# A change to a kernel

A Trainium2 kernel in raw Bass. Each change is traced through the code before it is run; then its result is given, and at the end why.

## The inputs

From the reference program:

~~~python
D_MODEL = 1024
BATCH = 1
SEQ = 256
DEPTH = 2
CHUNK = 64
N_A_LAYERS = DEPTH // 2
N_B_LAYERS = DEPTH - N_A_LAYERS
HEAD_DIM = 64
N_HEADS_A = D_MODEL // HEAD_DIM
N_HEADS_B = D_MODEL // HEAD_DIM
N_KV_HEADS_B = 4
GROUP_B = N_HEADS_B // N_KV_HEADS_B
WINDOW = 128
WINDOW_CHUNKS = WINDOW // CHUNK
Q_BLOCK = 128
D_FF = 2816
RMS_EPS = 1e-6
MACARON_WEIGHT = 0.5
N_NORMS = 6
kernel_name = "yoco_fox_swa_sink_macaron"
_drawn_inputs = setup_inputs
def setup_inputs(seed: int = 0) -> dict:
    key = jax.random.key(seed)
    ks = jax.random.split(key, 16)
    D, F = D_MODEL, D_FF
    hd_a = N_HEADS_A * HEAD_DIM
    hd_b = N_HEADS_B * HEAD_DIM
    kv_b = N_KV_HEADS_B * HEAD_DIM
    nrm = lambda k, shape, fan_in: jax.random.normal(k, shape, jnp.float32) * fan_in ** -0.5
    return {
        "x": jax.random.normal(ks[0], (BATCH, SEQ, D), jnp.float32),
        "ffn_w_gate": nrm(ks[1], (DEPTH, 2, D, F), D),
        "ffn_w_up": nrm(ks[2], (DEPTH, 2, D, F), D),
        "ffn_w_down": nrm(ks[3], (DEPTH, 2, F, D), F),
        "norm_g": 1.0 + 0.05 * jax.random.normal(ks[4], (DEPTH, N_NORMS, D), jnp.float32),
        "a_w_in": nrm(ks[5], (N_A_LAYERS, D, 3 * hd_a + N_HEADS_A), D),
        "a_b_f": jax.random.uniform(ks[6], (N_A_LAYERS, N_HEADS_A), jnp.float32, 1.0, 6.0),
        "a_w_o": nrm(ks[7], (N_A_LAYERS, hd_a, D), hd_a),
        "kv_norm_g": 1.0 + 0.05 * jax.random.normal(ks[8], (D,), jnp.float32),
        "b_w_kv": nrm(ks[9], (D, 2 * kv_b), D),
        "b_w_q": nrm(ks[10], (N_B_LAYERS, D, hd_b), D),
        "b_sinks": 0.5 * jax.random.normal(ks[11], (N_B_LAYERS, N_HEADS_B), jnp.float32),
        "b_w_o": nrm(ks[12], (N_B_LAYERS, hd_b, D), hd_b),
    }
def setup_inputs(seed=0):
    import zlib
    import numpy as np
    out = dict(_drawn_inputs(seed))
    spreads = {}
    factors = {}
    for name, (base, spread) in spreads.items():
        noise = np.random.default_rng([zlib.crc32(name.encode()), seed]).standard_normal(out[name].shape)
        drawn = base * np.exp(spread * noise) if base else spread * noise
        out[name] = __import__('jax').numpy.asarray(drawn.astype(out[name].dtype))
    for name, factor in factors.items():
        out[name] = (out[name] * factor).astype(out[name].dtype)
    return out
~~~

## The kernel

This version passes the check below. Parts that the changes do not touch are left out, as marked.

~~~python
from contextlib import ExitStack
import numpy as np
import concourse.bass as bass
from concourse import mybir
F32 = mybir.dt.float32
F32R = mybir.dt.float32r
ALU = mybir.AluOpType
ACT = mybir.ActivationFunctionType
AX = mybir.AxisListType
P = 128
NB = 2
D = 1024
DC = D // P
F = 2816
FC = 256
STEPS = F // FC
DH = 64
H = D // DH
PAIRS = H // 2
KVH = 4
COLS = 512
RING = 3
DMAS = 2
EPS = 1e-6
SEG = 3 * P
MASKED = -1.0e38
FAR = 1.0e38
GAINS = 3
GU = (0, 1)
HT = 2
Y = 4
SC = (0, 1)
PTB = (2, 3)
OT = 4
CB = 6
V0_BANKS = (2, 3)
FIRST_ROWS = (5, 6)
Q1_BANKS = (7, 6)
ROWS = (5, 7)
def constants():
    k, s = np.arange(P)[:, None], np.arange(P)[None, :]
    ident = np.eye(P)
    tri = k <= s
    diag = np.where(s <= k, 0.0, MASKED)
    causal = np.concatenate([diag, np.zeros((P, P)), diag], 1)
    q0, q1, keys = k, k + P, np.arange(2 * P)[None, :]
    def band(q, key):
        near = (key // 64 <= q // 64) & (key // 64 >= q // 64 - 1)
        return np.where(near, np.abs(q - key), FAR)
    dist = np.concatenate([band(q0, keys[:, :P]), band(q1, keys)], 1)
    return np.concatenate([ident, tri, np.ones((P, P)), causal, dist], 1).astype(np.float32)
def trunk(nc, x_in, w_gate, w_up, w_down, norm_g, a_w_in, a_b_f, a_w_o, kv_norm_g, b_w_kv, b_w_q,
          b_sinks, b_w_o, tables, out):
    ctx = ExitStack()
    with ctx:
        def sb(name, shape, dt=F32):
            return ctx.enter_context(nc.sbuf_tensor(name, shape, dt))
        def sem(name):
            return ctx.enter_context(nc.semaphore(name))
# ... lines 60 to 71 left out
        ht_last_lo = sb("ht_last_lo", [P, 2, NB * P], F32R)
        zeros = sb("zeros", [P, COLS], F32R)
        rows = sb("rows", [P, NB, COLS])
        silu = rows[:, 0, :].rearrange("p (t f) -> p t f", t=NB)
# ... lines 76 to 81 left out
        decay = sb("decay", [P, 2, SEG])
        table = sb("table", [P, 3 * P + 2 * SEG])
        ident, tri, ones = table[:, 0:P], table[:, P:2 * P], table[:, 2 * P:3 * P]
        tri_ones = table[:, P:3 * P]
        causal, dist = table[:, 3 * P:3 * P + SEG], table[:, 3 * P + SEG:]
        wf_raw = sb("wf_raw", [P, DC, H])
        wf_hi = sb("wf_hi", [P, DC, P], F32R)
        wf_lo = sb("wf_lo", [P, DC, P], F32R)
        f_rows = sb("f_rows", [H, NB * P])
        fz = sb("fz", [P, 4, NB, H])
        logf = sb("logf", [P, NB, H])
        c_tok = sb("c_tok", [P, NB, H])
        c_t = sb("c_t", [H, NB * P])
        bf = sb("bf", [P, H])
        sinks = sb("sinks", [P, H])
        half_power = sb("half_power", [P, 1])
        unread = sb("unread", [P, 8])
        ss_y = sb("ss_y", [P, NB, 2])
        ss_x = sb("ss_x", [P, NB])
        r_y = sb("r_y", [P, NB])
        r_x = sb("r_x", [P, NB])
        r_tmp = sb("r_tmp", [P, 2, NB])
        mx = sb("mx", [P, 2, 2, NB])
        neg_mx = sb("neg_mx", [P, 2, 2, NB])
        sums = sb("sums", [P, 2, 2, NB])
# ... lines 107 to 109 left out
        ps = ctx.enter_context(nc.psum_tensor("ps", [P, 8, 512], F32))
        raw_landed = [sem(f"raw_landed{i}") for i in range(RING)]
        hi_ready, lo_ready, unit_used = sem("hi_ready"), sem("lo_ready"), sem("unit_used")
        hi_half_ready, lo_half_ready = sem("hi_half_ready"), sem("lo_half_ready")
        x_landed = [sem(f"x_landed{t}") for t in range(NB)]
        gain_landed = [sem(f"gain_landed{i}") for i in range(GAINS)]
        ident_landed, table_landed, small_landed = sem("ident_landed"), sem("table_landed"), sem("small_landed")
        out_done = sem("out_done")
        zeros_ready, wf_hi_ready, wf_ready = sem("zeros_ready"), sem("wf_hi_ready"), sem("wf_ready")
        pool_step, dve_step, act_step = sem("pool_step"), sem("dve_step"), sem("act_step")
        sq_y_ready, r_y_ready, sq_x_ready, r_x_ready = (sem("sq_y_ready"), sem("r_y_ready"), sem("sq_x_ready"),
                                                        sem("r_x_ready"))
        x_ready, xg_ready, xt_raw = sem("x_ready"), sem("xg_ready"), sem("xt_raw")
        xt_hi_ready, xt_ready = sem("xt_hi_ready"), sem("xt_ready")
        gu0_ready, silu_ready, hid_ready, ht_raw = (sem("gu0_ready"), sem("silu_ready"), sem("hid_ready"),
                                                    sem("ht_raw"))
        ht_hi_ready, ht_ready, y0_ready = sem("ht_hi_ready"), sem("ht_ready"), sem("y0_ready")
        f_raw, f_rows_ready, f_t_raw, fz_ready, fe_ready = (sem("f_raw"), sem("f_rows_ready"), sem("f_t_raw"),
                                                            sem("fz_ready"), sem("fe_ready"))
        logf_ready, c_raw, c_ready = sem("logf_ready"), sem("c_raw"), sem("c_ready")
        rows_act, rows_dve, rows_t = sem("rows_act"), sem("rows_dve"), sem("rows_t")
        heads_act, heads_dve = sem("heads_act"), sem("heads_dve")
        cb_raw, decay_ready, sc_raw, logits_done = (sem("cb_raw"), sem("decay_ready"), sem("sc_raw"),
                                                    sem("logits_done"))
        neg_mx_ready, exp_ready, probs_ready = sem("neg_mx_ready"), sem("exp_ready"), sem("probs_ready")
        pt_raw, pt_ready, ot_raw, ot_hi_ready, ot_ready = (sem("pt_raw"), sem("pt_ready"), sem("ot_raw"),
                                                           sem("ot_hi_ready"), sem("ot_ready"))
        N_FFN, N_FOX, N_KV, N_SWA = 3 * STEPS, 16, 2, 8
        U_FFN0 = 0
        U_FOX = U_FFN0 + N_FFN
        U_FFN1 = U_FOX + N_FOX
        U_KV = U_FFN1 + N_FFN
        U_FFN2 = U_KV + N_KV
        U_SWA = U_FFN2 + N_FFN
        U_FFN3 = U_SWA + N_SWA
        U_FFN = [U_FFN0, U_FFN1, U_FFN2, U_FFN3]
        QK = [0, 4, 6, 10]
        V = [2, 8]
        F_OUT, S_OUT = 12, 4
        ROW_ORDER = ["qk0", "v0", "qk1", "qk2", "v1", "qk3", "kv", "q0", "q1"]
        TURN_ORDER = ["qk0", "qk1", "qk2", "qk3", "kv", "q0", "q1"]
        FFN_PREP = [0, 2, 4, 6]
        P_FOX, P_KV, P_SWA = 1, 3, 5
        VERSION = [0, 1, 2, 3, 3, 4, 5]
        GAIN_ROWS = [(0, 0), (0, 1), (0, 2), (0, 3), (0, 4), (0, 5), None, (1, 0), (1, 1), (1, 2), (1, 3), (1, 4),
                     (1, 5)]
        PRE = [0, 2, 4, 6, 7, 9, 11]
        POST = [1, 3, 5, 8, 10, 12]
        BOUNDARY = {1: 0, 2: 1, 3: 2, 5: 3, 6: 4}
        SUBLAYERS = len(POST)
        WEIGHT = [4.0, 1.0, 4.0, 4.0, 1.0, 4.0]
        QS = 2 * NB
        def made(order, name):
            return order.index(name) + 1
        def ot_bank(pair):
            last = pair % PAIRS - (PAIRS - 2)
            return OT if last < 0 else SC[last]
        def turn_banks(name):
            return PTB if name == "q0" else ROWS
        def looped(i):
            return not isinstance(i, int)
# ... lines 171 to 173 left out
            def load_gain(m):
                before = m - GAINS
                if before >= 0 and before in PRE:
                    sp.wait_ge(xg_ready, QS * (PRE.index(before) + 1))
                elif before >= 0:
                    sp.wait_ge(x_ready, QS * (POST.index(before) + 1))
                row = GAIN_ROWS[m]
                src = kv_norm_g if row is None else norm_g[row[0], row[1]]
                sp.dma_start(gains[:, m % GAINS, :], src.partition_broadcast(P)).then_inc(gain_landed[m % GAINS], 16)
            def load(u, pieces, i=0):
                if u >= RING or looped(i):
                    sp.wait_ge(lo_ready, u - RING + 1 + 3 * i)
                for dst, src in pieces:
                    sp.dma_start(dst, src).then_inc(raw_landed[u % RING], 16)
            def columns(u, w, cols, half):
                width = COLS // len(cols)
                load(u, [(w_raw[:, u % RING, :, n * width:(n + 1) * width],
                          w[half * 4 * P:(half + 1) * 4 * P, col:col + width].rearrange("(k p) n -> p k n", p=P))
                         for n, col in enumerate(cols)])
            def gate_up(u, l, j, half, step, i=0):
                rws = slice(half * 4 * P, (half + 1) * 4 * P)
                cols = bass.ds(step * FC, FC)
                load(u, [(w_raw[:, u % RING, :, n * FC:(n + 1) * FC],
                          w[l, j, rws, cols].rearrange("(k p) f -> p k f", p=P))
                         for n, w in enumerate((w_gate, w_up))], i)
            def down(u, l, j, step, i=0):
                load(u, [(w_raw[:, u % RING, 2 * n:2 * n + 2, :].rearrange("p a b -> p (a b)"),
                          w_down[l, j, bass.ds(step * FC + n * P, P), :]) for n in range(2)], i)
            def load_x(t):
                sp.dma_start(x[:, t, :], x_in[0, t * P:(t + 1) * P, :]).then_inc(x_landed[t], 16)
            def ffn(f, next_gains):
                l, j, u = f // 2, f % 2, U_FFN[f]
                gate_up(u, l, j, 0, 0)
                if f == 0:
                    load_x(1)
                gate_up(u + 1, l, j, 1, 0)
                gate_up(u + 2, l, j, 0, 1)
                gate_up(u + 3, l, j, 1, 1)
                down(u + 4, l, j, 0)
                for m in next_gains:
                    load_gain(m)
                with sp.Fori(1, STEPS - 1) as i:
                    gate_up(u + 2, l, j, 0, i + 1, i)
                    gate_up(u + 3, l, j, 1, i + 1, i)
                    down(u + 4, l, j, i, i)
                down(u + 32, l, j, STEPS - 1)
            def output_projection(u, w):
                for n in range(4):
                    col = COLS * (1 - n % 2)
                    columns(u + n, w, [col, col + COLS // 2], n // 2)
# ... lines 224 to 252 left out
        def _(pool):
            steps = [0]
            def chained(ins):
                steps[0] += 1
                ins.then_inc(pool_step, 1)
                pool.wait_ge(pool_step, steps[0])
            def reciprocal_rms(sums_of, dst, ready, n):
                t = n % NB
                chained(sums_of(r_tmp[:, n % 2, t:t + 1]))
                nc.gpsimd.tensor_tensor(dst[:, t:t + 1], r_tmp[:, n % 2, t:t + 1], half_power[:, :],
                                        ALU.pow).then_inc(ready, 1)
            def rms_y(b, t):
                pool.wait_ge(sq_y_ready, QS * b + 2 * t + 2)
                reciprocal_rms(lambda dst: nc.gpsimd.tensor_scalar(dst, ss_y[:, t, 0:1], ss_y[:, t, 1:2],
                                                                   WEIGHT[b] * EPS, ALU.add, ALU.add),
                               r_y, r_y_ready, NB * b + t)
            def rms_x(version, t):
                pool.wait_ge(sq_x_ready, NB * version + t + 1)
                reciprocal_rms(lambda dst: nc.gpsimd.tensor_scalar(dst, ss_x[:, t:t + 1], 1.0 / D, EPS, ALU.mult,
                                                                   ALU.add),
                               r_x, r_x_ready, NB * version + t)
            chained(nc.gpsimd.memset(half_power[:, :], -0.5))
            nc.gpsimd.memset(zeros[:, :].bitcast(F32), 0.0).then_inc(zeros_ready, 1)
            nc.gpsimd.memset(wf_hi[:, :, :].bitcast(F32), 0.0).then_inc(zeros_ready, 1)
            nc.gpsimd.memset(wf_lo[:, :, :].bitcast(F32), 0.0).then_inc(zeros_ready, 1)
            for v in range(SUBLAYERS + 1):
                for t in range(NB if v else 0):
# ... lines 280 to 283 left out
        def _(act):
            act.dma_start(table[:, 0:P], tables[:, 0:P]).then_inc(ident_landed, 16)
            tables_loaded = [0]
            def load_table(func):
                n = tables_loaded[0]
                tables_loaded[0] += 1
                nc.scalar.activation(unread[:, n:n + 1], half_power[:, :], func)
            def split(u, i=0):
                act.wait_ge(raw_landed[u % RING], DMAS * 16 * (u // RING + 1) + DMAS * 16 * i)
                if u >= RING or looped(i):
                    act.wait_ge(unit_used, u - RING + 1 + 3 * i)
                nc.scalar.activation(w_hi[:, u % RING], w_raw[:, u % RING], ACT.Copy).then_inc(hi_ready, 1)
            def split_in_halves(u):
                act.wait_ge(raw_landed[u], DMAS * 16)
                nc.scalar.activation(w_hi[:, u, 0:2], w_raw[:, u, 0:2], ACT.Copy).then_inc(hi_half_ready, 1)
                nc.scalar.activation(w_hi[:, u, 2:4], w_raw[:, u, 2:4], ACT.Copy).then_inc(hi_ready, 1)
            squared = []
            def square(src, dst, ready, value, scale=1.0):
                if squared:
                    act.wait_ge(*squared[-1])
                squared.append((ready, value))
                nc.scalar.activation(squares[:, 0:src.shape[-1]], src, ACT.Square, scale=scale,
                                     accum_out=dst).then_inc(ready, 1)
            def square_y(b, t, half):
                square(ps[:, Y + 2 * t + half, :], ss_y[:, t, half:half + 1], sq_y_ready,
                       QS * b + 2 * t + half + 1, scale=float(np.sqrt(WEIGHT[b] / D)))
            def square_x(version):
                for t in range(NB):
                    if version == 0:
                        act.wait_ge(x_landed[t], 16)
                    else:
                        act.wait_ge(x_ready, QS * (version - 1) + 2 * t + 2)
                    square(x[:, t, :], ss_x[:, t:t + 1], sq_x_ready, NB * version + t + 1)
            def xt_part(k, t, half):
                n = 2 * t + half
                act.wait_ge(xt_raw, QS * k + n + 1)
                nc.scalar.activation(xt_hi[:, k % 2, 4 * half:4 * half + 4, t * P:(t + 1) * P],
                                     ps[:, n, :].rearrange("p (c t) -> p c t", t=P),
                                     ACT.Copy).then_inc(xt_hi_ready, 1)
            def boundary(b, last_unit, k):
                act.wait_ge(y0_ready, b + 1)
                square_y(b, 0, 0)
                square_y(b, 0, 1)
                if k is not None:
                    split(last_unit + 2)
                    xt_part(k, 0, 0)
                act.wait_ge(unit_used, last_unit + 1)
                square_y(b, 1, 0)
                if k is not None:
                    xt_part(k, 0, 1)
                square_y(b, 1, 1)
                if k is not None:
                    split(last_unit + 3)
                    xt_part(k, 1, 0)
                    xt_part(k, 1, 1)
                    square_x(VERSION[k])
            def silu_step(f, u, n, i=0, first=False):
                for t in range(NB):
                    if t == 0:
                        act.wait_ge(gu0_ready, n + 1 + i)
                    else:
                        act.wait_ge(unit_used, u + 1 + 3 * i)
                    if first:
                        act.wait_ge(r_x_ready, NB * VERSION[FFN_PREP[f]] + t + 1)
                    if n > 0 or looped(i):
                        act.wait_ge(hid_ready, NB * (n + i) - NB + t + 1)
                    nc.scalar.activation(silu[:, t, :], ps[:, GU[t], 0:FC], ACT.Silu,
                                         scale=r_x[:, t:t + 1]).then_inc(silu_ready, 1)
            def ht_part(n, i=0, dst=ht_hi):
                act.wait_ge(ht_raw, n + 1 + i)
                nc.scalar.activation(dst[:, :, :], ps[:, HT, :].rearrange("p (c t) -> p c t", c=2),
                                     ACT.Copy).then_inc(ht_hi_ready, 1)
            def ffn(f):
                u, n = U_FFN[f], STEPS * f
                silu_step(f, u + 1, n, first=True)
                split(u + 3)
                ht_part(n)
                split(u + 4)
                with act.Fori(1, STEPS - 1) as i:
                    split(u + 2, i)
                    silu_step(f, u, n, i)
                    split(u + 3, i)
                    ht_part(n, i)
                    split(u + 4, i)
                split(u + 32)
                silu_step(f, u + 30, n + STEPS - 1)
                if f < 3:
                    split(u + 33)
                ht_part(n + STEPS - 1, dst=ht_last_hi)
            def rows_out(last_unit, dst, bank=ROWS[0]):
                act.wait_ge(unit_used, last_unit + 1)
                act.wait_ge(r_x_ready, NB * VERSION[P_FOX if last_unit < U_FFN1 else P_SWA] + NB)
                nc.scalar.activation(dst, ps[:, bank, :], ACT.Copy, scale=r_x[:, 0:1]).then_inc(rows_act, 1)
            def heads_out(name, dst, scale):
                act.wait_ge(rows_t, made(TURN_ORDER, name))
                nc.scalar.activation(dst, ps[:, turn_banks(name)[0], :].rearrange("p (c t) -> p c t", c=2), ACT.Copy,
                                     scale=scale).then_inc(heads_act, 1)
            def exps(pair):
                b, s, windowed = pair % 2, pair % 3, pair >= PAIRS
                act.wait_ge(neg_mx_ready, pair + 1)
                for j in range(2):
                    for t, cols in enumerate((slice(0, P), slice(P, SEG))):
                        last = nc.scalar.activation(probs[:, s, j, cols], probs[:, s, j, cols], ACT.Exp,
                                                    bias=neg_mx[:, b, j, t:t + 1], accum_out=sums[:, b, j, t:t + 1])
                if windowed:
                    last = nc.scalar.activation(sink_e[:, b], sink_d[:, b], ACT.Exp)
                last.then_inc(exp_ready, 1)
            def probs_t_out(pair):
                act.wait_ge(pt_raw, pair + 1)
                if pair >= 2:
                    act.wait_ge(ot_raw, pair - 1)
                for j in range(2):
                    last = nc.scalar.activation(probs_t[:, pair % 2, j, :], ps[:, PTB[j], 0:SEG], ACT.Copy)
                last.then_inc(pt_ready, 1)
            def ot_part(pair):
                act.wait_ge(ot_raw, pair + 1)
                nc.scalar.activation(xt_hi[:, 0, pair % PAIRS, :], ps[:, ot_bank(pair), 0:NB * P], ACT.Copy)\
                  .then_inc(ot_hi_ready, 1)
            def qk_rows_out(g):
                rows_out(U_FOX + QK[g] + 1, rows[:, 0, :], bank=(ROWS if g else FIRST_ROWS)[0])
            def q_out(g):
                heads_out(f"qk{g}", q_t[:, 2 * g:2 * g + 2, :], DH ** -0.5)
# ... lines 406 to 412 left out
            split_in_halves(1)
            square_x(0)
            split(2)
            act.dma_start(table[:, P:], tables[:, P:]).then_inc(table_landed, 16)
            act.dma_start(wf_raw[:, :, :], a_w_in[0, :, 3 * D:3 * D + H].rearrange("(k p) h -> p k h", p=P))\
               .then_inc(small_landed, 16)
            act.dma_start(bf[:, :], a_b_f[0].partition_broadcast(P)).then_inc(small_landed, 16)
            act.dma_start(sinks[:, :], b_sinks[0].partition_broadcast(P)).then_inc(small_landed, 16)
            ffn(0)
            U = U_FOX
            act.wait_ge(small_landed, 48)
            act.wait_ge(zeros_ready, 3)
            nc.scalar.activation(wf_hi[:, :, 0:H], wf_raw[:, :, :], ACT.Copy).then_inc(wf_hi_ready, 1)
            boundary(0, U - 1, P_FOX)
            qk_rows_out(0)
            split(U + 3)
            act.wait_ge(f_raw, 1)
            nc.scalar.activation(f_rows[:, :], ps[0:H, 0, 0:NB * P], ACT.Copy).then_inc(f_rows_ready, 1)
            q_out(0)
            split(U + 4)
            act.wait_ge(fz_ready, 1)
            nc.scalar.activation(fz[:, 2], fz[:, 1], ACT.Exp).then_inc(act_step, 1)
            act.wait_ge(act_step, 1)
            nc.scalar.activation(fz[:, 3], fz[:, 2], ACT.Ln, bias=1.0).then_inc(fe_ready, 1)
            split(U + 5)
            act.wait_ge(c_raw, 1)
            nc.scalar.activation(c_t[:, :], ps[0:H, 1, 0:NB * P], ACT.Copy)
            nc.scalar.activation(c_tok[:, :, :], ps[:, 1, NB * P:NB * P + NB * H].rearrange("p (t h) -> p t h", h=H),
                                 ACT.Copy).then_inc(c_ready, 1)
            load_table(ACT.Exp)
            rows_out(U + V[0] + 1, v_rows[:, 0, 0:COLS], bank=V0_BANKS[0])
            split(U + 6)
            exps(0)
            probs_t_out(0)
            split(U + 7)
            exps(1)
            qk_rows_out(1)
            ot_part(0)
            q_out(1)
# ... lines 452 to 505 left out
            U = U_SWA
# ... lines 507 to 536 left out
        def _(dve):
            steps = [0]
            def chained(ins):
                steps[0] += 1
                ins.then_inc(dve_step, 1)
                dve.wait_ge(dve_step, steps[0])
            def split(u, i=0):
                dve.wait_ge(hi_ready, u + 1 + 3 * i)
                nc.vector.tensor_tensor(w_lo[:, u % RING], w_raw[:, u % RING], w_hi[:, u % RING].bitcast(F32),
                                        ALU.subtract).then_inc(lo_ready, 1)
            def split_half(u, n):
                part = (slice(None), u % RING, slice(2 * n, 2 * n + 2))
                if n == 0 and u < 2:
                    dve.wait_ge(hi_half_ready, u + 1)
                else:
                    dve.wait_ge(hi_ready, u + 1)
                nc.vector.tensor_tensor(w_lo[part], w_raw[part], w_hi[part].bitcast(F32),
                                        ALU.subtract).then_inc(lo_ready if n else lo_half_ready, 1)
            def gain(m, half):
                dve.wait_ge(gain_landed[m % GAINS], 16 * (m // GAINS + 1))
                return gains[:, m % GAINS, half * COLS:(half + 1) * COLS]
            def pregain(k, t, half):
                cols = slice(half * COLS, (half + 1) * COLS)
                nc.vector.tensor_tensor(xg[:, t, cols], x[:, t, cols], gain(PRE[k], half), ALU.mult)\
                  .then_inc(xg_ready, 1)
            def output_times_gain(b, t, half):
                dve.wait_ge(sq_y_ready, QS * b + 2 * t + half + 1)
                steps[0] += 1
                nc.vector.tensor_tensor(xg[:, t, half * COLS:(half + 1) * COLS], ps[:, Y + 2 * t + half, :],
                                        gain(POST[b], half), ALU.mult).then_inc(dve_step, 1)
                return steps[0]
            def residual(b, t, half, step):
                cols = slice(half * COLS, (half + 1) * COLS)
                dve.wait_ge(r_y_ready, NB * b + t + 1)
                dve.wait_ge(dve_step, step)
                nc.vector.scalar_tensor_tensor(out=x[:, t, cols], in0=xg[:, t, cols], scalar=r_y[:, t:t + 1],
                                               in1=x[:, t, cols], op0=ALU.mult, op1=ALU.add).then_inc(x_ready, 1)
            def next_gain(b, k, t, half):
                dve.wait_ge(x_ready, QS * b + 2 * t + half + 1)
                pregain(k, t, half)
            def xt_part(k, t, half):
                n = 2 * t + half
                dve.wait_ge(xt_hi_ready, QS * k + n + 1)
                cols = (slice(None), k % 2, slice(4 * half, 4 * half + 4), slice(t * P, (t + 1) * P))
                nc.vector.tensor_tensor(xt_lo[cols], ps[:, n, :].rearrange("p (c t) -> p c t", t=P),
                                        xt_hi[cols].bitcast(F32), ALU.subtract).then_inc(xt_ready, 1)
            def boundary(b, last_unit, k):
                scaled = [output_times_gain(b, 0, half) for half in range(2)]
                for half in range(2):
                    residual(b, 0, half, scaled[half])
                    next_gain(b, k, 0, half)
                xt_part(k, 0, 0)
                scaled = [output_times_gain(b, 1, 0)]
                xt_part(k, 0, 1)
                split_half(last_unit + 2, 0)
                residual(b, 1, 0, scaled[0])
                next_gain(b, k, 1, 0)
                split_half(last_unit + 2, 1)
                xt_part(k, 1, 0)
                scaled.append(output_times_gain(b, 1, 1))
                residual(b, 1, 1, scaled[1])
                next_gain(b, k, 1, 1)
                xt_part(k, 1, 1)
            def hid_step(n, i=0):
                for t in range(NB):
                    dve.wait_ge(silu_ready, NB * n + t + 1 + NB * i)
                    if n > 0 or looped(i):
                        dve.wait_ge(ht_raw, n + i)
                    nc.vector.scalar_tensor_tensor(out=hid[:, t, :], in0=ps[:, GU[t], FC:2 * FC],
                                                   scalar=r_x[:, t:t + 1], in1=silu[:, t, :], op0=ALU.mult,
                                                   op1=ALU.mult).then_inc(hid_ready, 1)
            def ht_part(n, i=0, hi=ht_hi, lo=ht_lo):
                dve.wait_ge(ht_hi_ready, n + 1 + i)
                nc.vector.tensor_tensor(lo[:, :, :], ps[:, HT, :].rearrange("p (c t) -> p c t", c=2),
                                        hi[:, :, :].bitcast(F32), ALU.subtract).then_inc(ht_ready, 1)
            def ffn(f):
                u, n = U_FFN[f], STEPS * f
                hid_step(n)
                split(u + 3)
                ht_part(n)
                split(u + 4)
                with dve.Fori(1, STEPS - 1) as i:
                    split(u + 2, i)
                    hid_step(n, i)
                    split(u + 3, i)
                    ht_part(n, i)
                    split(u + 4, i)
                split(u + 32)
                hid_step(n + STEPS - 1)
                ht_part(n + STEPS - 1, hi=ht_last_hi, lo=ht_last_lo)
                if f < 3:
                    split(u + 33)
            def rows_out(last_unit, dst, bank=ROWS[1]):
                dve.wait_ge(unit_used, last_unit + 1)
                dve.wait_ge(r_x_ready, NB * VERSION[P_FOX if last_unit < U_FFN1 else P_SWA] + NB)
                nc.vector.tensor_scalar(dst, ps[:, bank, :], r_x[:, 1:2], None, ALU.mult).then_inc(rows_dve, 1)
            def heads_out(name, dst, scale):
                dve.wait_ge(rows_t, made(TURN_ORDER, name))
                nc.vector.tensor_scalar(dst, ps[:, turn_banks(name)[1], :].rearrange("p (c t) -> p c t", c=2), scale, None,
                                        ALU.mult).then_inc(heads_dve, 1)
            def logits(pair):
                p, b, s, windowed = pair % PAIRS, pair % 2, pair % 3, pair >= PAIRS
                if not windowed:
                    dve.wait_ge(cb_raw, p + 1)
                    spread = ps[:, CB, :].rearrange("p (h s) -> p h s", h=2)
                    for cols, src in ((slice(0, P), slice(0, P)), (slice(P, SEG), slice(0, 2 * P))):
                        width = cols.stop - cols.start
                        last = nc.vector.scalar_tensor_tensor(
                            out=decay[:, :, cols], in0=spread[:, :, src], scalar=-1.0,
                            in1=causal[:, cols].unsqueeze(1).to_broadcast([P, 2, width]), op0=ALU.mult, op1=ALU.add)
                    last.then_inc(decay_ready, 1)
                    dve.wait_ge(decay_ready, p + 1)
                dve.wait_ge(sc_raw, pair + 1)
                if pair >= 3:
                    dve.wait_ge(pt_raw, pair - 2)
                for j in range(2):
                    h = 2 * p + j
                    if windowed:
                        slope = float(np.float32(2.0) ** np.float32(-8.0 * (h + 1) / H))
                        last = nc.vector.scalar_tensor_tensor(out=probs[:, s, j, :], in0=dist, scalar=-slope,
                                                              in1=ps[:, SC[j], 0:SEG], op0=ALU.mult, op1=ALU.add)
                    else:
                        for t, cols in enumerate((slice(0, P), slice(P, SEG))):
                            last = nc.vector.scalar_tensor_tensor(
                                out=probs[:, s, j, cols], in0=ps[:, SC[j], cols], scalar=c_tok[:, t, h:h + 1],
                                in1=decay[:, j, cols], op0=ALU.add, op1=ALU.add)
                last.then_inc(logits_done, 1)
                dve.wait_ge(logits_done, pair + 1)
                nc.vector.reduce_max(mx[:, b, :, 0], probs[:, s, :, 0:P], AX.X)
                chained(nc.vector.reduce_max(mx[:, b, :, 1], probs[:, s, :, P:SEG], AX.X))
                if windowed:
                    sink = sinks[:, 2 * p:2 * p + 2].unsqueeze(2).to_broadcast([P, 2, NB])
                    chained(nc.vector.tensor_tensor(mx[:, b], mx[:, b], sink, ALU.max))
                    nc.vector.tensor_tensor(sink_d[:, b], sink, mx[:, b], ALU.subtract)
                nc.vector.tensor_scalar(neg_mx[:, b], mx[:, b], -1.0, None, ALU.mult).then_inc(neg_mx_ready, 1)
            def normalise(pair):
                b, s = pair % 2, pair % 3
                dve.wait_ge(exp_ready, pair + 1)
                if pair >= PAIRS:
                    chained(nc.vector.tensor_tensor(sums[:, b], sums[:, b], sink_e[:, b], ALU.add))
                chained(nc.vector.reciprocal(recip[:, b], sums[:, b]))
                for j in range(2):
                    for t, cols in enumerate((slice(0, P), slice(P, SEG))):
                        last = nc.vector.tensor_scalar(probs[:, s, j, cols], probs[:, s, j, cols],
                                                       recip[:, b, j, t:t + 1], None, ALU.mult)
                last.then_inc(probs_ready, 1)
            def ot_part(pair):
                dve.wait_ge(ot_hi_ready, pair + 1)
                nc.vector.tensor_tensor(xt_lo[:, 0, pair % PAIRS, :], ps[:, ot_bank(pair), 0:NB * P],
                                        xt_hi[:, 0, pair % PAIRS, :].bitcast(F32), ALU.subtract).then_inc(ot_ready, 1)
            def qk_rows_out(g):
                rows_out(U_FOX + QK[g] + 1, rows[:, 1, :], bank=(ROWS if g else FIRST_ROWS)[1])
            def k_out(g):
                heads_out(f"qk{g}", k_t[:, 2 * g:2 * g + 2, :], 1.0)
# ... lines 691 to 705 left out
            U = U_FOX
            dve.wait_ge(wf_hi_ready, 1)
            dve.wait_ge(table_landed, 16)
            nc.vector.tensor_tensor(wf_lo[:, :, 0:H], wf_raw[:, :, :], wf_hi[:, :, 0:H].bitcast(F32),
                                    ALU.subtract).then_inc(wf_ready, 1)
            boundary(0, U - 1, P_FOX)
            split(U + 2)
# ... lines 713 to 716 left out
            f_tok = ps[:, 1, 0:NB * H].rearrange("p (t h) -> p t h", h=H)
            for t in range(NB):
                last = nc.vector.scalar_tensor_tensor(out=fz[:, 0, t, :], in0=f_tok[:, t, :], scalar=r_x[:, t:t + 1],
                                                      in1=bf[:, :], op0=ALU.mult, op1=ALU.add)
            chained(last)
            chained(nc.vector.scalar_tensor_tensor(out=fz[:, 1], in0=fz[:, 0], scalar=-1.0, in1=fz[:, 0],
                                                   op0=ALU.mult, op1=ALU.min))
            nc.vector.tensor_scalar(fz[:, 0], fz[:, 0], 0.0, None, ALU.min).then_inc(fz_ready, 1)
            split(U + 4)
            dve.wait_ge(fe_ready, 1)
            nc.vector.tensor_tensor(logf[:, :, :], fz[:, 0], fz[:, 3], ALU.subtract).then_inc(logf_ready, 1)
            split(U + 5)
            rows_out(U + V[0] + 1, v_rows[:, 1, 0:COLS], bank=V0_BANKS[1])
            logits(0)
            split(U + 6)
            normalise(0)
            logits(1)
            split(U + 7)
            qk_rows_out(1)
            normalise(1)
            ot_part(0)
            k_out(1)
            logits(2)
            split(U + 8)
            normalise(2)
# ... lines 742 to 798 left out
            U = U_SWA
# ... lines 800 to 837 left out
        def _(pe):
            def transpose_x(k, t, half):
                pe.wait_ge(xg_ready, QS * k + 2 * t + half + 1)
                for c in range(4):
                    last = nc.tensor.transpose(ps[:, 2 * t + half, c * P:(c + 1) * P],
                                               xg[:, t, (4 * half + c) * P:(4 * half + c + 1) * P], ident)
                last.then_inc(xt_raw, 1)
            def half_unit(u, t, parity, half, bank, chunks=range(4)):
                slot = u % RING
                for k in chunks:
                    left = (slice(None), parity, 4 * half + k, slice(t * P, (t + 1) * P))
                    start, stop = half == 0 and k == 0, half == 1 and k == 3
                    nc.tensor.matmul(ps[:, bank, :], xt_hi[left], w_hi[:, slot, k, :], start=start, stop=False)
                    nc.tensor.matmul(ps[:, bank, :], xt_hi[left], w_lo[:, slot, k, :], start=False, stop=False)
                    last = nc.tensor.matmul(ps[:, bank, :], xt_lo[left], w_hi[:, slot, k, :], start=False, stop=stop)
                return last
            def unit(u, parity, half, banks, block0_done=None, i=0):
                pe.wait_ge(lo_ready, u + 1 + 3 * i)
                last = half_unit(u, 0, parity, half, banks[0])
                if block0_done is not None:
                    last.then_inc(block0_done, 1)
                half_unit(u, 1, parity, half, banks[1]).then_inc(unit_used, 1)
# ... lines 860 to 871 left out
            def block1_of_first_unit(k, u, parity, bank):
                pe.wait_ge(xt_ready, QS * k + 3)
                half_unit(u, 1, parity, 0, bank, range(2))
                if k > 0:
                    transpose_x(k, 1, 1)
                half_unit(u, 1, parity, 0, bank, range(2, 4)).then_inc(unit_used, 1)
            def first_units(k, u, parity, banks, block0_done=None):
                if k > 0:
                    last = block0_of_first_units(k, u, parity, banks[0])
                else:
                    for t in range(NB):
                        for half in range(2):
                            transpose_x(k, t, half)
                    pe.wait_ge(xt_ready, 2)
                    for half in range(2):
                        pe.wait_ge(lo_half_ready, half + 1)
                        half_unit(u + half, 0, parity, half, banks[0], range(2))
                        pe.wait_ge(lo_ready, u + half + 1)
                        last = half_unit(u + half, 0, parity, half, banks[0], range(2, 4))
                if block0_done is not None:
                    last.then_inc(block0_done, 1)
                block1_of_first_unit(k, u, parity, banks[1])
                pe.wait_ge(xt_ready, QS * k + 4)
                half_unit(u + 1, 1, parity, 1, banks[1]).then_inc(unit_used, 1)
            def keys_values_and_first_units(u):
                k = P_KV
# ... lines 898 to 905 left out
                half_unit(u, 0, 0, 0, GU[0])
                pe.wait_ge(xt_ready, QS * (k + 1) + 2)
                pe.wait_ge(lo_ready, u + 2)
                half_unit(u + 1, 0, 0, 1, GU[0], range(2))
                transpose_x(k + 1, 1, 0)
                transpose_x(k + 1, 1, 1)
                half_unit(u + 1, 0, 0, 1, GU[0], range(2, 4)).then_inc(gu0_ready, 1)
                for half in range(2):
                    pe.wait_ge(xt_ready, QS * (k + 1) + half + 3)
                    half_unit(u + half, 1, 0, half, GU[1]).then_inc(unit_used, 1)
                turn("kv")
                heads_done("kv")
            def clear_y():
                for bank in range(Y, Y + 4):
                    nc.tensor.matmul(ps[:, bank, :], zeros[:, 0:P], zeros[:, :], start=True, stop=False,
                                     skip_group_check=True)
            def transpose_h(n, i=0):
                for t in range(NB):
                    pe.wait_ge(hid_ready, NB * n + t + 1 + NB * i)
                    for c in range(2):
                        last = nc.tensor.transpose(ps[:, HT, (2 * c + t) * P:(2 * c + t + 1) * P],
                                                   hid[:, t, c * P:(c + 1) * P], ident)
                last.then_inc(ht_raw, 1)
            def down_part(u, t, c, hi=ht_hi, lo=ht_lo, stop=False):
                slot, tokens = u % RING, slice(t * P, (t + 1) * P)
                for left, w in ((hi, w_hi), (hi, w_lo), (lo, w_hi)):
                    for half in range(2):
                        last = nc.tensor.matmul(ps[:, Y + 2 * t + half, :], left[:, c, tokens],
                                                w[:, slot, 2 * c + half, :], start=False,
                                                stop=stop and left is lo, skip_group_check=True)
                return last
            def down(u, n, i=0):
                pe.wait_ge(ht_ready, n + 1 + i)
                pe.wait_ge(lo_ready, u + 1 + 3 * i)
                for t in range(NB):
                    for c in range(2):
                        last = down_part(u, t, c)
                last.then_inc(unit_used, 1)
            def ffn(f):
                u, n, k = U_FFN[f], STEPS * f, FFN_PREP[f]
                if k == P_KV + 1:
                    keys_values_and_first_units(u)
                else:
                    first_units(k, u, 0, GU, block0_done=gu0_ready)
                clear_y()
                with pe.Fori(0, STEPS - 2) as i:
                    transpose_h(n, i)
                    unit(u + 2, 0, 0, GU, i=i)
                    unit(u + 3, 0, 1, GU, block0_done=gu0_ready, i=i)
                    down(u + 4, n, i=i)
                n += STEPS - 2
                transpose_h(n)
                unit(u + 29, 0, 0, GU)
                unit(u + 30, 0, 1, GU, block0_done=gu0_ready)
                pe.wait_ge(ht_ready, n + 1)
                pe.wait_ge(lo_ready, u + 32)
                down_part(u + 31, 0, 0)
                down_part(u + 31, 0, 1)
                transpose_h(n + 1)
                down_part(u + 31, 1, 0)
                pe.wait_ge(ht_ready, n + 2)
                pe.wait_ge(lo_ready, u + 33)
                down_part(u + 32, 0, 0, ht_last_hi, ht_last_lo)
                down_part(u + 32, 0, 1, ht_last_hi, ht_last_lo, stop=True).then_inc(y0_ready, 1)
                down_part(u + 31, 1, 1).then_inc(unit_used, 1)
                down_part(u + 32, 1, 0, ht_last_hi, ht_last_lo)
                down_part(u + 32, 1, 1, ht_last_hi, ht_last_lo, stop=True).then_inc(unit_used, 1)
            def rows_done(name):
                pe.wait_ge(rows_act, made(ROW_ORDER, name))
                pe.wait_ge(rows_dve, made(ROW_ORDER, name))
            def heads_done(name):
                pe.wait_ge(heads_act, made(TURN_ORDER, name))
                pe.wait_ge(heads_dve, made(TURN_ORDER, name))
            def turn(name):
                rows_done(name)
                for c in range(4):
                    for t in range(NB):
                        at = ((c % 2) * 2 + t) * P
                        last = nc.tensor.transpose(ps[:, turn_banks(name)[c // 2], at:at + P], rows[:, t, c * P:(c + 1) * P],
                                                   ident)
                last.then_inc(rows_t, 1)
            def forget_gates():
                pe.wait_ge(wf_ready, 1)
                for c in range(DC):
                    for left, right in ((wf_hi, xt_hi), (wf_hi, xt_lo), (wf_lo, xt_hi)):
                        last = nc.tensor.matmul(ps[:, 0, 0:NB * P], left[:, c, :], right[:, P_FOX % 2, c, :],
                                                start=c == 0 and left is wf_hi and right is xt_hi,
                                                stop=c == DC - 1 and left is wf_lo)
                last.then_inc(f_raw, 1)
            def forget_tokens():
                pe.wait_ge(f_rows_ready, 1)
                for t in range(NB):
                    last = nc.tensor.transpose(ps[:, 1, t * H:(t + 1) * H], f_rows[:, t * P:(t + 1) * P],
                                               ident[0:H, 0:H])
                last.then_inc(f_t_raw, 1)
            def forget_sums():
                pe.wait_ge(logf_ready, 1)
                nc.tensor.matmul(ps[0:H, 1, 0:NB * P], logf[:, 0, :], tri_ones, start=True, stop=False)
                nc.tensor.matmul(ps[0:H, 1, P:NB * P], logf[:, 1, :], tri, start=False, stop=True)
                c = ps[:, 1, NB * P:NB * P + NB * H]
                nc.tensor.matmul(c[:, 0:H], tri, logf[:, 0, :], start=True, stop=True)
                nc.tensor.matmul(c[:, H:2 * H], ones, logf[:, 0, :], start=True, stop=False)
                nc.tensor.matmul(c[:, H:2 * H], tri, logf[:, 1, :], start=False, stop=True).then_inc(c_raw, 1)
            def scores(pair):
                p, windowed = pair % PAIRS, pair >= PAIRS
                if not windowed:
                    if p:
                        pe.wait_ge(decay_ready, p)
                    for j in range(2):
                        h = 2 * p + j
                        last = nc.tensor.matmul(ps[:, CB, j * NB * P:(j + 1) * NB * P],
                                                ident[0:H, h:h + 1].to_broadcast([H, P]), c_t[:, :], start=True,
                                                stop=True)
                    last.then_inc(cb_raw, 1)
                if pair == PAIRS + 4:
                    heads_done("q1")
                if pair:
                    pe.wait_ge(logits_done, pair)
                for j in range(2):
                    heads = slice(j * DH, (j + 1) * DH)
                    keys = k_t[heads, p // 2 if windowed else p, :]
                    nc.tensor.matmul(ps[:, SC[j], 0:P], q_t[heads, p, 0:P], keys[:, 0:P], start=True, stop=True)
                    last = nc.tensor.matmul(ps[:, SC[j], P:SEG], q_t[heads, p, P:NB * P], keys, start=True, stop=True)
                last.then_inc(sc_raw, 1)
            def transpose_probs(pair):
                pe.wait_ge(probs_ready, pair + 1)
                if pair:
                    pe.wait_ge(pt_ready, pair)
                for j in range(2):
                    for n in range(3):
                        last = nc.tensor.transpose(ps[:, PTB[j], n * P:(n + 1) * P],
                                                   probs[:, pair % 3, j, n * P:(n + 1) * P], ident)
                last.then_inc(pt_raw, 1)
            def values(pair):
# ... lines 1040 to 1045 left out
                for j in range(2):
# ... lines 1047 to 1049 left out
                    pt = probs_t[:, pair % 2, j, :]
                    nc.tensor.matmul(o, v[:, 0, :], pt[:, 0:2 * P], start=True, stop=False)
                    last = nc.tensor.matmul(o[:, P:2 * P], v[:, 1, :], pt[:, 2 * P:SEG], start=False, stop=True)
                last.then_inc(ot_raw, 1)
            def out_part(u, n, t, pairs_done, chunks=range(4)):
                pe.wait_ge(lo_ready, u + n + 1)
                last = PAIRS - 2 if n == 1 and t == 0 else 4 * (n // 2) + chunks[-1] + 1
                pe.wait_ge(ot_ready, pairs_done + last)
                return half_unit(u + n, t, 0, n // 2, Y + 2 * t + 1 - n % 2, chunks)
            def output_rest(u, pairs_done, done=0):
                out_part(u, 2, 0, pairs_done, range(done, 3))
                values(pairs_done + PAIRS - 1)
                out_part(u, 3, 0, pairs_done, range(3))
                out_part(u, 2, 0, pairs_done, range(3, 4))
                out_part(u, 3, 0, pairs_done, range(3, 4)).then_inc(y0_ready, 1)
                out_part(u, 2, 1, pairs_done, range(done, 4)).then_inc(unit_used, 1)
                out_part(u, 3, 1, pairs_done).then_inc(unit_used, 1)
            pe.wait_ge(ident_landed, 16)
            pe.wait_ge(zeros_ready, 3)
            ffn(0)
            pe.wait_ge(table_landed, 16)
            U = U_FOX
            first_units(P_FOX, U + QK[0], 1, FIRST_ROWS)
            forget_gates()
            turn("qk0")
            forget_tokens()
            unit(U + V[0], 1, 0, V0_BANKS)
            forget_sums()
            unit(U + V[0] + 1, 1, 1, V0_BANKS)
            pe.wait_ge(c_ready, 1)
            heads_done("qk0")
            scores(0)
            unit(U + QK[1], 1, 0, ROWS)
            scores(1)
            rows_done("v0")
            transpose_probs(0)
            unit(U + QK[1] + 1, 1, 1, ROWS)
            values(0)
            turn("qk1")
            transpose_probs(1)
            heads_done("qk1")
            scores(2)
            unit(U + QK[2], 1, 0, ROWS)
# ... lines 1093 to 1128 left out
            U = U_SWA
# ... lines 1130 to 1168 left out
_INS = ["x", "ffn_w_gate", "ffn_w_up", "ffn_w_down", "norm_g", "a_w_in", "a_b_f", "a_w_o", "kv_norm_g", "b_w_kv",
        "b_w_q", "b_sinks", "b_w_o"]
_OUTS = [((1, NB * P, D), "float32")]
def kernel(**inputs):
# ... lines 1173 to 1178 left out
    for name in [*_INS, "tables"]:
        a = _np.ascontiguousarray(constants() if name == "tables" else inputs[name])
        arrays[f"in_{name}_dram"] = a
        args.append(nc.dram_tensor(f"in_{name}_dram", a.shape, _mybir.dt.from_np(a.dtype), kind="ExternalInput").ap())
    for i, (shape, dtype) in enumerate(_OUTS):
        dt = _mybir.dt.from_np(_np.dtype(dtype))
        args.append(nc.dram_tensor(f"out_{i}_dram", shape, dt, kind="ExternalOutput").ap())
# ... lines 1186 to 1189 left out
~~~

## The check

Each version is built for the chip and then run in the instruction-level simulator with its race detector on. The run must end, and the outputs must be finite and agree with the reference within bounds. A version can fail by a data race, a semaphore race, a deadlock, NaN or inf, wrong values, a read of memory that it has not written, or a refusal by the build. The simulator fills memory that was never written with NaN and refuses most reads of bytes that still belong to an earlier tile.

## Change 1, to the kernel above

~~~diff
--- before.py
+++ after.py
@@ -91,7 +91,9 @@
         fz = sb("fz", [P, 4, NB, H])
         logf = sb("logf", [P, NB, H])
         c_tok = sb("c_tok", [P, NB, H])
-        c_t = sb("c_t", [H, NB * P])
+        c_hi = sb("c_hi", [H, NB * P], F32R)
+        c_lo = sb("c_lo", [H, NB * P], F32R)
+        pick = sb("pick", [H, H], F32R)
         bf = sb("bf", [P, H])
         sinks = sb("sinks", [P, H])
         half_power = sb("half_power", [P, 1])
@@ -124,6 +126,7 @@
         gu0_ready, silu_ready, hid_ready, ht_raw = (sem("gu0_ready"), sem("silu_ready"), sem("hid_ready"),
                                                     sem("ht_raw"))
         ht_hi_ready, ht_ready, y0_ready = sem("ht_hi_ready"), sem("ht_ready"), sem("y0_ready")
+        c_hi_ready, c_lo_ready = sem("c_hi_ready"), sem("c_lo_ready")
         f_raw, f_rows_ready, f_t_raw, fz_ready, fe_ready = (sem("f_raw"), sem("f_rows_ready"), sem("f_t_raw"),
                                                             sem("fz_ready"), sem("fe_ready"))
         logf_ready, c_raw, c_ready = sem("logf_ready"), sem("c_raw"), sem("c_ready")
@@ -422,6 +425,7 @@
             U = U_FOX
             act.wait_ge(small_landed, 48)
             act.wait_ge(zeros_ready, 3)
+            nc.scalar.activation(pick[:, :], ident[0:H, 0:H], ACT.Copy)
             nc.scalar.activation(wf_hi[:, :, 0:H], wf_raw[:, :, :], ACT.Copy).then_inc(wf_hi_ready, 1)
             boundary(0, U - 1, P_FOX)
             qk_rows_out(0)
@@ -436,7 +440,7 @@
             nc.scalar.activation(fz[:, 3], fz[:, 2], ACT.Ln, bias=1.0).then_inc(fe_ready, 1)
             split(U + 5)
             act.wait_ge(c_raw, 1)
-            nc.scalar.activation(c_t[:, :], ps[0:H, 1, 0:NB * P], ACT.Copy)
+            nc.scalar.activation(c_hi[:, :], ps[0:H, 1, 0:NB * P], ACT.Copy).then_inc(c_hi_ready, 1)
             nc.scalar.activation(c_tok[:, :, :], ps[:, 1, NB * P:NB * P + NB * H].rearrange("p (t h) -> p t h", h=H),
                                  ACT.Copy).then_inc(c_ready, 1)
             load_table(ACT.Exp)
@@ -726,6 +730,9 @@
             dve.wait_ge(fe_ready, 1)
             nc.vector.tensor_tensor(logf[:, :, :], fz[:, 0], fz[:, 3], ALU.subtract).then_inc(logf_ready, 1)
             split(U + 5)
+            dve.wait_ge(c_hi_ready, 1)
+            nc.vector.tensor_tensor(c_lo[:, :], ps[0:H, 1, 0:NB * P], c_hi[:, :].bitcast(F32),
+                                    ALU.subtract).then_inc(c_lo_ready, 1)
             rows_out(U + V[0] + 1, v_rows[:, 1, 0:COLS], bank=V0_BANKS[1])
             logits(0)
             split(U + 6)
@@ -882,6 +889,8 @@
                     for t in range(NB):
                         for half in range(2):
                             transpose_x(k, t, half)
+                        if t == 0:
+                            keep_clock(0)
                     pe.wait_ge(xt_ready, 2)
                     for half in range(2):
                         pe.wait_ge(lo_half_ready, half + 1)
@@ -915,6 +924,9 @@
                     half_unit(u + half, 1, 0, half, GU[1]).then_inc(unit_used, 1)
                 turn("kv")
                 heads_done("kv")
+            def keep_clock(matmuls):
+                for _ in range(matmuls):
+                    nc.tensor.matmul(ps[:, Y, :], zeros[:, 0:P], zeros[:, :], start=True, stop=True)
             def clear_y():
                 for bank in range(Y, Y + 4):
                     nc.tensor.matmul(ps[:, bank, :], zeros[:, 0:P], zeros[:, :], start=True, stop=False,
@@ -1013,9 +1025,10 @@
                         pe.wait_ge(decay_ready, p)
                     for j in range(2):
                         h = 2 * p + j
-                        last = nc.tensor.matmul(ps[:, CB, j * NB * P:(j + 1) * NB * P],
-                                                ident[0:H, h:h + 1].to_broadcast([H, P]), c_t[:, :], start=True,
-                                                stop=True)
+                        for part in (c_hi, c_lo):
+                            last = nc.tensor.matmul(ps[:, CB, j * NB * P:(j + 1) * NB * P],
+                                                    pick[:, h:h + 1].to_broadcast([H, P]), part[:, :],
+                                                    start=part is c_hi, stop=part is c_lo)
                     last.then_inc(cb_raw, 1)
                 if pair == PAIRS + 4:
                     heads_done("q1")
@@ -1064,8 +1077,9 @@
                 out_part(u, 3, 0, pairs_done, range(3, 4)).then_inc(y0_ready, 1)
                 out_part(u, 2, 1, pairs_done, range(done, 4)).then_inc(unit_used, 1)
                 out_part(u, 3, 1, pairs_done).then_inc(unit_used, 1)
+            pe.wait_ge(zeros_ready, 1)
+            keep_clock(10)
             pe.wait_ge(ident_landed, 16)
-            pe.wait_ge(zeros_ready, 3)
             ffn(0)
             pe.wait_ge(table_landed, 16)
             U = U_FOX
@@ -1077,6 +1091,7 @@
             forget_sums()
             unit(U + V[0] + 1, 1, 1, V0_BANKS)
             pe.wait_ge(c_ready, 1)
+            pe.wait_ge(c_lo_ready, 1)
             heads_done("qk0")
             scores(0)
             unit(U + QK[1], 1, 0, ROWS)
~~~

### Trace

**Step 1. The diff, hunk by hunk.**
- Buffers: `c_t` [16, 256] F32 goes. `c_hi`, `c_lo` [16, 256] and `pick` [16, 16], all F32R, arrive.
- Semaphores: `c_hi_ready` and `c_lo_ready` are added.
- Activation queue: a copy of `ident[0:H, 0:H]` into `pick`, before the `wf_hi` copy.
- Activation queue: the bank 1 copy goes to `c_hi` and now increments `c_hi_ready`; the `c_tok` copy follows it.
- Vector queue: after `split(U + 5)`, a wait on `c_hi_ready`, then `c_lo` from `ps[0:H, 1, 0:256]` minus `c_hi`.
- `first_units`: `keep_clock(0)` after the t = 0 transposes.
- `keep_clock`: zero matmuls into bank Y = 4.
- `scores`: two matmuls per head into CB = 6, with `pick` stationary.
- Tensor start: a wait for `zeros_ready` of 1 and ten matmuls; the wait for 3 is removed.
- Tensor queue: a wait on `c_lo_ready` after the one on `c_ready`.

**Step 2. Space and names.** Per partition, 1024 bytes become 1024 + 1024 + 64, a growth of 1088. Several allocations are left out, so no total can be formed. Two semaphores are small against the 256 on the core, of which some are reserved. The one printed reader of `c_t`, in `scores`, is changed. Left-out lines cannot be checked for another.

**Step 3. Who writes `pick`, and is `ident` there?** The first 128 table columns are loaded by `act.dma_start(table[:, 0:P], ...)`, which increments `ident_landed`. The activation queue shows no direct wait on it here. However, the tensor queue waits `ident_landed` at 16 before `ffn(0)`, and its transposes increment `ht_raw` afterwards. The activation queue's `ht_part` waits on `ht_raw` throughout `ffn(0)`, which precedes the `pick` copy. The load is therefore ordered before it.

`pick` has no increment of its own. Many activation instructions later, the `c_tok` copy increments `c_ready`, and the tensor queue waits for that before `scores(0)`. The Trainium skill's PSUM page calls the ScalarE queue strict FIFO, so the signal follows the `pick` write.

**Step 4. Are the new operands legal and exact?** In `scores`, `pick[:, h:h + 1].to_broadcast([H, P])` is 16 × 128, and `part` is 16 × 256. Both are F32R, start at partition 0 and contract over 16 rows. For pair 0 the outputs are columns 0:256 and 256:512 of bank 6, within one bank.

Head 0 runs hi with start and lo with stop; head 1 then starts its own group. The second start clears bits over the bank, but head 0 is finished, and its data stays. Entries of `pick` are 0 or 1, so hi + lo reconstructs the sum closely. `decay_ready` at p still guards CB for later pairs.

`c_lo` has one PSUM input and one SBUF input, a legal pair for the vector engine. Values look sound.

**Step 5. The early start.** Pool clears `zeros`, then `wf_hi`, then `wf_lo`, each incrementing `zeros_ready`. Can a later increment meet the wait for 1 first? Each Q7 core takes its share in order, and an instruction completes when all eight have finished, so the first increment belongs to `zeros`. The matmuls read only `zeros`.

The wait for 3 also covered `wf_hi` and `wf_lo`. `forget_gates` waits `wf_ready`; the vector engine gives that after `wf_hi_ready`, and the activation engine gives that after `zeros_ready` of 3. The padded columns are covered through this chain.

Ten writes to bank 4 come before any other printed use of it, and `clear_y` later restarts banks 4 to 7 on the same engine. `keep_clock(0)` emits nothing. The function is defined before `ffn(0)` is called.

**Step 6. Does the new chain hang?** The vector engine increments `logf_ready` before `split(U + 5)`. The tensor queue reaches `forget_sums` after `unit(U + 2)`, then gives `c_raw`. The activation queue's split of U + 5 waits for `unit_used` of U + 3, supplied by that unit. It then takes `c_raw` and writes `c_hi`. The vector engine then writes `c_lo`, and the tensor queue proceeds. No member of the chain waits for `scores(0)`, so there is no cycle.

**Step 7. Bank 1 after the sums.** Before the change both copies out of bank 1 ran on the activation engine:
- `c_hi`: `ps[0:H, 1, 0:NB * P]`, incrementing `c_hi_ready`.
- `c_tok`: `ps[:, 1, NB * P:NB * P + NB * H]`, columns 256:288, incrementing `c_ready`.

The vector engine now waits `c_hi_ready` at 1 and reads `ps[0:H, 1, 0:256]`. Is that read ordered with the `c_tok` read? The value 1 comes from the first copy alone. The vector engine does not wait `c_ready` before `c_lo`, and the activation engine does not wait `c_lo_ready` before `c_tok`. The two reads are unordered on different engines. Both cover partitions 0 to 15 of bank 1, in quadrant 0.

Disjoint columns do not help: the Trainium skill's PSUM page states that VectorE and ScalarE on one bank and quadrant at once collide, reads against reads included, and may return wrong data.

**Step 8. How likely is an overlap in time?** The activation engine finishes its split of U + 5, then does two short copies if `c_raw` is already there. The vector engine starts its own split of 2048 fp32 elements when that activation split ends, which takes about 2.3 µs. `c_tok` would often be done by then. If `c_raw` comes late, `c_lo` starts just as `c_tok` does. Order thus rests on timing, not on a semaphore. A detector that works from waits and counts read pairs by bank will report it; one that only sees address overlap or actual overlap will not.

**Step 9. Later use of bank 1.** `scores(0)` writes SC[1] = 1. The tensor queue waits both `c_ready` and `c_lo_ready`, so that overwrite is ordered after both reads. `unit(U + 3)` in between writes banks 2 and 3.

**Step 10. Weighing.** Values, liveness, the early start and the F32R operands close. The one open place is bank 1, where `c_lo` and `c_tok` read without order. The forecast is a PSUM bank conflict reported as a data race, with real doubt because both accesses are reads at different columns and would usually be apart in time.

Verdict before the run: it fails with a data race (chance of passing: 45 in 100).

### Result

The version failed with a data race.

~~~text
PsumBankConflict: PSUM bank conflict (core 0): DVE READ(ps) and the earlier Activation READ(ps) both use PSUM bank 1, partitions 0-31, and nothing orders them: the earlier instruction is Activation instruction #105 and engine DVE is only synchronized with Activation instructions through #104.
Prior Instruction I-692 : ACT Activation out=[dt.float32@c_tok_set:[[32, 128], [1, 32]]] in=[dt.float32@ps_set+768:[[4096, 128], [1, 32]], 0, 1, 0] func=ActivationFunctionType.Copy  update:S[c_ready]++1
Current Instruction I-1498 : DVE TensorTensor wait:S[c_hi_ready]>=1 out=[dt.float32r@c_lo_set:[[256, 16], [1, 256]]] in=[dt.float32@ps_set+512:[[4096, 16], [1, 256]], dt.float32@c_hi_set:[[256, 16], [1, 256]]] op=AluOpType.subtract  update:S[c_lo_ready]++1
~~~

## Trying a fix

Step 7 found it: DVE's `c_lo` subtract (I-1498), synchronized only through Activation #104 by `c_hi_ready`, is unordered with the `c_tok` copy (I-692, #105) in bank 1, partitions 0-31. A wait by DVE on `c_ready` supplies that order and leaves `c_tok` undelayed.

~~~diff
--- before.py
+++ after.py
@@ -732,4 +732,5 @@
             split(U + 5)
             dve.wait_ge(c_hi_ready, 1)
+            dve.wait_ge(c_ready, 1)
             nc.vector.tensor_tensor(c_lo[:, :], ps[0:H, 1, 0:NB * P], c_hi[:, :].bitcast(F32),
                                     ALU.subtract).then_inc(c_lo_ready, 1)
~~~

`c_ready` is incremented by the `c_tok` copy itself, so its wait puts DVE's bank 1 read after both Activation reads. `c_tok` needs only `c_raw`, already needed by `c_hi`, so no cycle arises, and no buffer or semaphore is added. The tensor queue still waits `c_lo_ready` before `scores(0)` overwrites bank 1. What remains is a fault the stop hid, in the later F32R scores or in left-out lines; that weighs lightly. Chance of passing: 90 in 100.

The patched version passed the check.

The run confirms that no fault lay hidden behind the first in this check; the patched version was not run on a chip. The added wait cures the fault: the subtract that writes `c_lo` can no longer read bank 1 while the `c_tok` copy reads it. It gives up only that overlap and keeps the whole change. `dve.wait_ge(c_hi_ready, 1)` is now redundant, since `c_ready` comes later on the same queue.

## Why change 1 failed

The rule is that two engines may not touch one PSUM bank and quadrant unordered, reads included. It comes from the Trainium skill's PSUM page, and the check applies it. Before the change both copies out of bank 1 were on Activation's queue, in order, with no DVE read beside them.

If the two reads overlap in time on a chip, they collide and may return wrong data; whether they would overlap was not tried.

The trace in hindsight. Step 7 decided it. One detail of it is off: its list under "Before the change" names `c_hi` and `c_hi_ready`, which only the change brings; before it that copy went to `c_t` and raised no semaphore. Recounted and right: growth 1088 bytes; columns 256:288; the split of U + 5 waiting for `unit_used` of U + 3, raised by unit U + 2; 2048 elements at about 2.3 µs. The result settles step 8's doubt about the detector: it works from ordering and counts read pairs by bank and quadrant, whatever the columns. Step 2's total and any left-out reader of `c_t` stayed open in the trace; the patched version, with the same buffers and no `c_t`, settles both. Step 8's guess at how often the reads overlap on a chip was not run.

To carry over. When a second engine gains an access to a PSUM bank, check that waits order it, one way or the other, against every access of the other engines to that bank and quadrant, including reads of other columns issued after the increment waited for.
